# A change to a kernel

A Trainium2 kernel in Tile. Each change is traced through the code before it is run; then its result is given, and at the end why.

## The inputs

From the reference program:

~~~python
D_MODEL = 2048
BATCH = 1
SEQ = 256
DEPTH = 1
DEC_BATCH = 8
DEC_SEQ = 1
PAST_LEN = 256
PAGE_SIZE = 128
W_A = 2048
N_A_GROUPS = 8
A_GROUP = W_A // N_A_GROUPS
CHUNK = 128
W_B = 2048
N_B_BLOCKS = 16
B_BLOCK = W_B // N_B_BLOCKS
CONV_W = 4
C_RG = 8.0
N_HEADS = 16
HEAD_DIM = 128
N_KV = 4
N_IDX_HEADS = 16
IDX_DIM = 64
TOPK_MAX = 256
QBLOCK = 128
N_BRANCH = 3
EPS = 1e-6
SPLIT_SIZES = (W_A, W_A, W_A, W_B, W_B, N_HEADS * HEAD_DIM, N_KV * HEAD_DIM, N_KV * HEAD_DIM, N_IDX_HEADS * IDX_DIM, IDX_DIM, N_IDX_HEADS, N_HEADS * HEAD_DIM, N_BRANCH * D_MODEL)
N_IN = sum(SPLIT_SIZES)
kernel_name = 'hybrid_gmlp_rglru_dsa_decode_step'
_drawn_inputs = setup_inputs
def setup_inputs(seed: int = 0) -> dict:
    kit = iter(jax.random.split(jax.random.key(seed), 40))
    f32 = jnp.float32
    def nrm(shape, s=1.0):
        return jax.random.normal(next(kit), shape, f32) * s
    n_pages = PAST_LEN // PAGE_SIZE
    n_phys = (DEC_BATCH * n_pages * 5) // 4
    a_c = jax.random.uniform(next(kit), (DEPTH, W_B), f32, 0.9, 0.999)
    p = a_c ** (1.0 / C_RG)
    perm = jax.random.permutation(next(kit), n_phys)
    return {
        'x_prompt': nrm((BATCH, SEQ, D_MODEL)),
        'x_sample': nrm((DEC_BATCH, DEC_SEQ, D_MODEL)),
        'c_prompt': nrm((BATCH, D_MODEL)),
        'c_sample': nrm((DEC_BATCH, D_MODEL)),
        'cache_k': nrm((DEPTH, n_phys, PAGE_SIZE, N_KV, HEAD_DIM)),
        'cache_v': nrm((DEPTH, n_phys, PAGE_SIZE, N_KV, HEAD_DIM)),
        'cache_kidx': nrm((DEPTH, n_phys, PAGE_SIZE, IDX_DIM)),
        'state_conv': nrm((DEPTH, DEC_BATCH, CONV_W - 1, W_B)),
        'state_h': nrm((DEPTH, DEC_BATCH, W_B), 0.5),
        'page_table': perm[:DEC_BATCH * n_pages].reshape(DEC_BATCH, n_pages).astype(jnp.int32),
        'w_mod': nrm((DEPTH, D_MODEL, 3 * D_MODEL), 0.5 * D_MODEL ** -0.5),
        'b_mod': nrm((DEPTH, 3 * D_MODEL), 0.01),
        'g_pre': 1.0 + nrm((DEPTH, D_MODEL), 0.02),
        'w_in': nrm((DEPTH, D_MODEL, N_IN), D_MODEL ** -0.5),
        'g_v': 1.0 + nrm((DEPTH, W_A), 0.02),
        'w_s': nrm((DEPTH, N_A_GROUPS, CHUNK, CHUNK), CHUNK ** -0.5),
        'b_s': nrm((DEPTH, N_A_GROUPS, CHUNK), 0.01),
        'w_conv': nrm((DEPTH, CONV_W, W_B), CONV_W ** -0.5),
        'b_conv': nrm((DEPTH, W_B), 0.01),
        'w_rg_a': nrm((DEPTH, N_B_BLOCKS, B_BLOCK, B_BLOCK), B_BLOCK ** -0.5),
        'b_rg_a': nrm((DEPTH, W_B), 0.01),
        'w_rg_x': nrm((DEPTH, N_B_BLOCKS, B_BLOCK, B_BLOCK), B_BLOCK ** -0.5),
        'b_rg_x': nrm((DEPTH, W_B), 0.01),
        'lam': jnp.log(p) - jnp.log1p(-p),
        'w_pa': nrm((DEPTH, W_A, D_MODEL), W_A ** -0.5),
        'w_pb': nrm((DEPTH, W_B, D_MODEL), W_B ** -0.5),
        'w_pc': nrm((DEPTH, N_HEADS * HEAD_DIM, D_MODEL), (N_HEADS * HEAD_DIM) ** -0.5),
        'w_out': nrm((DEPTH, D_MODEL, D_MODEL), D_MODEL ** -0.5),
        'g_post': 1.0 + nrm((DEPTH, D_MODEL), 0.02),
    }
def setup_inputs(seed=0):
    import zlib
    import numpy as np
    out = dict(_drawn_inputs(seed))
    spreads = {}
    factors = {'g_pre': 2.709,
     'g_v': 7.583,
     'b_s': 8.0,
     'b_rg_a': 37.181,
     'b_rg_x': 26.454,
     'g_post': 23.345,
     'b_conv': 3.097}
    for name, (base, spread) in spreads.items():
        noise = np.random.default_rng([zlib.crc32(name.encode()), seed]).standard_normal(out[name].shape)
        drawn = base * np.exp(spread * noise) if base else spread * noise
        out[name] = jnp.asarray(drawn.astype(out[name].dtype))
    for name, factor in factors.items():
        out[name] = (out[name] * factor).astype(out[name].dtype)
    return out
~~~

## The kernel

This version passes the check below. Parts that the changes do not touch are left out, as marked.

~~~python
from collections import defaultdict
from contextlib import ExitStack
import concourse.bass as bass
import concourse.tile as tile
from concourse import mybir
from concourse._compat import with_exitstack
F32 = mybir.dt.float32
F32R = mybir.dt.float32r
I32 = mybir.dt.int32
AF = mybir.ActivationFunctionType
OP = mybir.AluOpType
PSUM = bass.MemoryType.PSUM
P = 128
D = 2048
KB = D // P
NP = 256
NS = 8
T = NP + NS
PAGES = 2
N_PHYS = 20
KEYS = 257
EPS = 1e-6
# ... lines 23 to 27 left out
U, VA, ZA, XB, ZB, Q, K, V, QI, KI, WI, ZC, GM = (
    0, 2048, 4096, 6144, 8192, 10240, 12288, 12800, 13312, 14336, 14400, 14416, 16464)
ORDER = [("ki", 0)]
ORDER += [("k", j) for j in range(4)] + [("v", j) for j in range(4)] + [("qi", j) for j in range(8)]
ORDER += [("va", j) for j in range(KB)] + [("q", j) for j in range(KB)] + [("zc", j) for j in range(KB)]
ORDER += [x for j in range(KB) for x in (("g2", j), ("pc", j))]
ORDER += [x for j in range(KB) for x in (("u", j), ("za", j))]
ORDER += [x for j in range(KB) for x in (("g0", j), ("pa", j))]
# ... lines 36 to 44 stand in the diff
    def __init__(self):
        self.at = defaultdict(list)
        self.now = 0
    def spawn(self, gen, delay=1):
        self.at[self.now + delay].append(gen)
    def run(self):
        for gen in self.at.pop(self.now, []):
            d = next(gen, None)
            if d is not None:
                self.at[self.now + d].append(gen)
        self.now += 1
    def drain(self):
        while self.at:
            self.run()
@with_exitstack
def trunk_kernel(ctx: ExitStack, tc: tile.TileContext, a: dict, o: dict):
    nc = tc.nc
    act, dve, pool, pe, sp = nc.scalar, nc.vector, nc.gpsimd, nc.tensor, nc.sync
    const = ctx.enter_context(tc.tile_pool(name="const", bufs=1))
    big = ctx.enter_context(tc.tile_pool(name="big", bufs=6))
    wpool = ctx.enter_context(tc.tile_pool(name="wpool", bufs=1))
# ... lines 66 to 69 left out
    def slot(name, dt=F32, shape=(P, KB, T)):
        return big.tile(list(shape), dt, name=name, tag="big")
    def w(name, n=T, bufs=12):
        return work.tile([P, n], F32, name=name, tag="w", bufs=bufs)
    def acc(name):
        return ps.tile([P, 512], F32, name=name, tag="acc", bufs=3)
    def pss(name):
        return ps.tile([P, 512], F32, name=name, tag="s", bufs=3)
    def pst(name):
        return ps.tile([P, 512], F32, name=name, tag="t", bufs=2)
    copy = lambda out, x, scale=1.0: act.activation(out, x, AF.Copy, scale=scale)
    mul = lambda out, x, y: dve.tensor_tensor(out, x, y, OP.mult)
    add = lambda out, x, y: dve.tensor_tensor(out, x, y, OP.add)
    sub = lambda out, x, y: dve.tensor_tensor(out, x, y, OP.subtract)
    stt = lambda out, x, s, y, p, q: dve.scalar_tensor_tensor(out, x, s, y, op0=p, op1=q)
    f32 = lambda x: x.bitcast(F32)
# ... lines 86 to 92 stand in the diff
    dve.memset(ones, 1.0)
    jp = const.tile([P, P], I32, name="jp")
    pool.iota(jp, pattern=[[1, P]], base=0, channel_multiplier=-1)
    ident = const.tile([P, P], F32, name="ident")
    dve.tensor_scalar(ident, jp, 0.0, None, op0=OP.is_equal)
    def prm(c, k, n=1):
        return par[:, c + k:c + k + n]
    mA = const.tile([P, KB, 9], F32, name="mA")
# ... lines 101 to 111 stand in the diff
    rowc = const.tile([P, 16], F32, name="rowc")
    st = par[:, C_SC:C_END].rearrange("p (k j b) -> p k j b", k=KB, j=3)
    h0 = par[:, C_SH:C_SC].rearrange("p (k b) -> p k b", k=KB)
    tch = w("tch")
    ctf = ct.rearrange("p k r -> p (k r)")
# ... lines 117 to 243 stand in the diff
    dve.tensor_copy(ptf, pti)
    pidx = ctile("pidx", [P, 2])
    pool.iota(pidx[:, 0:1], pattern=[[0, 1]], base=0, channel_multiplier=1, allow_small_or_imprecise_dtypes=True)
    pool.iota(pidx[0:64, 1:2], pattern=[[0, 1]], base=0, channel_multiplier=1, allow_small_or_imprecise_dtypes=True)
    pool.iota(pidx[64:P, 1:2], pattern=[[0, 1]], base=0, channel_multiplier=1, allow_small_or_imprecise_dtypes=True)
    rows = ctile("rows", [P, 5, 16], I32)
    rowf = ctile("rowf", [P, 16])
    dve.tensor_scalar(rowf, ptf, 128.0, pidx[:, 0:1], op0=OP.mult, op1=OP.add)
# ... lines 252 to 263 stand in the diff
    sel = ctile("sel", [NS, 4, 32])
    dve.memset(sel, 0.0)
    dve.tensor_scalar(sel[:, :, 0:8], sli.rearrange("p (c x) -> p c x", c=4), 0.0, None, op0=OP.is_equal)
    rep = ctile("rep", [16, NS, 16])
    dve.tensor_copy(rep, ident[0:16, None, 0:16].to_broadcast([16, NS, 16]))
    blk = ctile("blk", [P, NS])
    dve.memset(blk, 1.0)
    pool.affine_select(blk, blk, [[-16, NS]], OP.is_ge, 0.0, base=0, channel_multiplier=1)
    pool.affine_select(blk, blk, [[16, NS]], OP.is_ge, 0.0, base=15, channel_multiplier=-1)
    qipad = ctile("qipad", [P, 4, 64])
    pool.memset(qipad, 0.0)
    qpad = [ctile(f"qpad{i}", [P, 4, 64]) for i in range(2)]
# ... lines 276 to 281 stand in the diff
    vsb = ctile("vsb", [P, 512])
    wiT = ctile("wiT", [16, T])
    kiT = ctile("kiT", [P, T])
    wn = ctile("wn", [P, 2, 16])
    wsel = ctile("wsel", [P, NS])
    score = ctile("score", [P, 384])
# ... lines 288 to 302 stand in the diff
            pe.transpose(p[:, c * 16:c * 16 + 16], wiT[:, c * P:(c + 1) * P], ident[0:16, 0:16])
        pe.matmul(p[:, 32:32 + NS], rep.rearrange("p b h -> p (b h)"), wiT[:, NP:T], start=True, stop=True,
                  skip_group_check=True)
# ... lines 306 to 322 stand in the diff
            pe.transpose(p[:, c * P:(c + 1) * P], vt[:, c * P:(c + 1) * P], ident)
        pe.transpose(p[0:NS, 256:384], vt[:, NP:T], ident)
        dve.tensor_copy(vn[:, :, j * P:(j + 1) * P], p[:, 0:256].rearrange("p (c d) -> p c d", c=2))
        dve.tensor_copy(vs8[:, j * P:(j + 1) * P], p[0:NS, 256:384])
        if j == 3:
            yield 2
            p = pst("vsP")
            pe.matmul(p, sel.rearrange("b c r -> b (c r)"), vs8, start=True, stop=True)
            copy(vsb, p)
    def post_qi(j, src):
        qi = w("qi")
        copy(qi, src)
        qs = qi[:, NP:T].rearrange("p (c s) -> p c s", c=4)
        for e in range(2):
            for s in range(2):
                pool.tensor_copy(qipad[64 * e:64 * e + 64, :, 48 * s + 2 * j + e],
# ... lines 339 to 347 left out
        for e in range(2):
# ... lines 349 to 351 left out
            for c, (lo, hi) in enumerate(((0, P), (P, 384))):
                if hd == 0:
                    dve.tensor_scalar(score[:, lo:hi], r[:, lo:hi], wn[:, c, 0:1], None, op0=OP.mult)
                else:
                    stt(score[:, lo:hi], r[:, lo:hi], wn[:, c, hd:hd + 1], score[:, lo:hi], OP.mult, OP.add)
        if j == 7:
            tasks.spawn(top_k(), 1)
    def causal(x, fill):
        pool.affine_select(x[:, 0:P], x[:, 0:P], [[-1, P]], OP.is_ge, fill, base=0, channel_multiplier=1)
        pool.affine_select(x[:, P:384], x[:, P:384], [[-1, NP]], OP.is_ge, fill, base=P, channel_multiplier=1)
    def top_k():
        causal(score, FILL)
        p = pss("slP")
# ... lines 365 to 371 stand in the diff
        yield 1
        p = pst("ssP")
        pe.matmul(p[0:NS, 0:KEYS], wsel, sr[:, 0:KEYS], start=True, stop=True)
        copy(ss, p[0:NS, 0:KEYS])
        mx = [ctile(f"mx{i}", [P, 8]) for i in range(3)]
        for r in range(TOPK // 8):
# ... lines 378 to 392 stand in the diff
        pe.matmul(p[:, 0:KEYS], sel.rearrange("b c r -> b (c r)"), ss, start=True, stop=True)
        copy(biasr, p[:, 0:KEYS])
    def post_va(j, src):
        if j == 0:
            S["vA"] = slot("vA", shape=(P, 2, D))
# ... lines 398 to 400 left out
        act.activation(s, g, AF.Square)
        if j == 0:
            pool.tensor_copy(sqacc, s)
# ... lines 404 to 416 stand in the diff
                          skip_group_check=True)
            pe.matmul(p[:, 2:2 + NS], ones, sqacc[:, NP:T], start=True, stop=True, skip_group_check=True)
# ... lines 419 to 442 stand in the diff
        p = pss("sP")
        pe.matmul(p[:, 0:P], qt[:, 0:P], kT[:, n, 0:P], start=True, stop=True, skip_group_check=True)
        pe.matmul(p[:, P:384], qt[:, P:NP], kT[:, n, 0:NP], start=True, stop=True, skip_group_check=True)
# ... lines 446 to 458 stand in the diff
        pe.matmul(p[:, P:NP], vn[:, 1, n * P:(n + 1) * P], et[:, NP:384], start=False, stop=True,
                  skip_group_check=True)
        copy(S["oc"][:, h, 0:NP], p[:, 0:NP])
    def softmax(e, parts):
        m = ctile("sm", [P, 8], bufs=4)
        for i, (s, b, lo, hi) in enumerate(parts):
            dve.tensor_tensor_reduce(out=e[:, lo:hi], in0=s, in1=b, op0=OP.add, op1=OP.max, scale=1.0,
                                     scalar=FILL, accum_out=m[:, i:i + 1])
        k = len(parts)
        dve.tensor_scalar(m[:, 2:2 + k], m[:, 0:k], -SCALE, None, op0=OP.mult)
        for i, (s, b, lo, hi) in enumerate(parts):
            act.activation(e[:, lo:hi], e[:, lo:hi], AF.Exp, bias=m[:, 2 + i:3 + i], scale=SCALE,
                           accum_out=m[:, 4 + i:5 + i])
# ... lines 472 to 495 stand in the diff
        yield 1
        p = pst("spT")
        for i in range(2):
            pe.transpose(p[:, i * P:(i + 1) * P], e[:, i * P:(i + 1) * P], ident)
# ... lines 500 to 502 left out
        yield 1
        p = pst("soP")
        first = True
        for s in range(2):
            for g in range(PAGES):
                for c in range(4):
                    pe.matmul(p[32 * c:32 * c + 32, 0:P], ppad[n % 2][:, g, c, 32 * s:32 * s + 32],
# ... lines 510 to 515 stand in the diff
        p = pst("soT")
        pe.transpose(p[:, 0:P], so[:, 0:P], ident)
# ... lines 518 to 525 stand in the diff
        if scale == 1.0:
            sub(al[:, j, :], x, f32(ah[:, j, :]))
        else:
            stt(al[:, j, :], x, scale, f32(ah[:, j, :]), OP.mult, OP.subtract)
    def operands(j):
        if j == 0:
            S["ah"] = slot("ah", F32R)
            S["al"] = slot("al", F32R)
    def silu2(src):
        t = w("tz")
        act.activation(t, src, AF.Tanh, scale=0.5)
        d = w("dz")
        stt(d, t, 1.0, src, OP.add, OP.mult)
# ... lines 539 to 546 stand in the diff
        hi_lo(j, x)
    G = {}
    def post_g(j, src):
# ... lines 550 to 552 left out
        yield
    def post_pc(j, src):
        if j == 0:
            S["mg"] = slot("mg")
        stt(S["mg"][:, j, :], G.pop(j), 1.0, src, OP.add, OP.mult)
        return
        yield
# ... lines 560 to 604 left out
    def post_xb(j, src):
# ... lines 606 to 628 left out
        stt(ti, ti, 1.0, xc, OP.add, OP.mult)
        a2 = w("a2")
        pool.tensor_tensor(a2, aa, aa, OP.mult)
        stt(th, a2, 1.0, th, OP.add, OP.mult)
        yield 1
        act.activation(th, th, AF.Sqrt, scale=0.25)
        mul(ti, ti, th)
        h = w("h")
        dve.tensor_tensor_scan(h[:, 0:NP], aa[:, 0:NP], ti[:, 0:NP], 0.0, OP.mult, OP.add)
        mul(h[:, NP:T], aa[:, NP:T], h0[:, j, :])
        add(h[:, NP:T], h[:, NP:T], ti[:, NP:T])
        pool.tensor_copy(hout[:, j, :], h[:, NP - 1:T])
        yield 1
        x = w("hx")
# ... lines 643 to 650 stand in the diff
        yield
    def post_out(j, src):
        if j == 0:
# ... lines 654 to 665 stand in the diff
        yield
    POST = dict(ki=post_ki, k=post_k, v=post_v, qi=post_qi, va=post_va, q=post_q, zc=post_zc, g2=post_g, pc=post_pc,
                u=post_u, za=post_za, g0=post_g, pa=post_pa, xb=post_xb, zb=post_zb, g1=post_g1, pb=post_pb,
                out=post_out)
    def start_a():
        phase.close()
        ab = phase.enter_context(tc.tile_pool(name="branches", bufs=1))
        S["wsT"] = ab.tile([P, 8, P], F32, name="wsT")
        S["bsb"] = ab.tile([P, 8, P], F32, name="bsb")
        sp.dma_start(S["wsT"], a["wsT"])
        sp.dma_start(S["bsb"].rearrange("p g i -> p (g i)"),
                     bass.AP(tensor=a["bs"].tensor, offset=0, ap=[[0, P], [1, 1024]]))
        sp.dma_start(rowc, bass.AP(tensor=a["bs"].tensor, offset=1024, ap=[[0, P], [1, 16]]))
# ... lines 679 to 685 left out
    def log_sigmoid(ab, out, x):
# ... lines 687 to 690 left out
        dve.tensor_scalar(t[1], t[0], 2.0, None, op0=OP.add)
        dve.reciprocal(t[1], t[1])
        mul(t[0], t[0], t[1])
        mul(t[1], t[0], t[0])
        last = 19
        dve.tensor_scalar(t[2], t[1], 1.0 / last, 1.0 / (last - 2), op0=OP.mult, op1=OP.add)
        for d in range(last - 4, 0, -2):
            mul(t[2], t[2], t[1])
            dve.tensor_scalar(t[2], t[2], 1.0 / d, None, op0=OP.add)
        mul(t[2], t[2], t[0])
        dve.tensor_scalar(t[3], x, 0.0, 4.0, op0=OP.min, op1=OP.mult)
        stt(out, t[2], -8.0, t[3], OP.mult, OP.add)
    def start_b():
        S["wrg"] = slot("wrg", shape=(P, 2, KB, P))
        sp.dma_start(S["wrg"], a["wrg"])
# ... lines 706 to 720 stand in the diff
        early = j < EARLY
        if early or k0 == 0:
# ... lines 723 to 737 stand in the diff
                copy(pj, c[:, 0:T])
            elif not last:
                add(pj, c[:, 0:T], pj)
# ... lines 741 to 758 stand in the diff
    import numpy as np
# ... lines 760 to 779 stand in the diff
    c = np.concatenate([i["c_prompt"], i["c_sample"]], 0)
    par = np.concatenate([feat(v).reshape(P, -1) for v in (
        i["g_pre"][0], i["g_v"][0], i["g_post"][0], i["b_mod"][0].reshape(3, D), i["b_conv"][0], i["w_conv"][0],
        i["b_rg_a"][0], i["b_rg_x"][0], i["lam"][0])] + [
# ... lines 784 to 790 stand in the diff
        cv=i["cache_v"][0].transpose(2, 0, 1, 3).reshape(-1, P),
        cidx=i["cache_kidx"][0].transpose(0, 2, 1).reshape(-1, P),
        wsT=i["w_s"][0].transpose(2, 0, 1),
        bs=np.concatenate([i["b_s"][0].reshape(-1), i["w_s"][0, :, 0, 0], i["b_s"][0, :, 0]])[None],
        wrg=np.stack([i["w_rg_a"][0], i["w_rg_x"][0]]).transpose(2, 0, 1, 3))
    return {k: np.ascontiguousarray(v) for k, v in ins.items()}
OUTS = dict(y=(P, KB, T), k=(P, 4, T), v=(4, P, T), ki=(64, T), conv=(P, KB, 27), h=(P, KB, 9), gv=(P, KB, NS))
def _build(nc, ins):
    a = {n: nc.dram_tensor(f"in_{n}", v.shape, mybir.dt.from_np(v.dtype), kind="ExternalInput").ap()
         for n, v in ins.items()}
    o = {n: nc.dram_tensor(f"out_{n}", s, F32, kind="ExternalOutput").ap() for n, s in OUTS.items()}
    with tile.TileContext(nc) as tc:
        trunk_kernel(tc, a, o)
def _results(r):
    import numpy as np
    y, k, v, ki, conv, h, gv = (np.asarray(r[f"out_{n}"]) for n in OUTS)
    def rows(x):
# ... lines 808 to 810 left out
    vt = v.transpose(2, 0, 1)
    kit = ki.T
    cv = conv.transpose(2, 1, 0).reshape(27, D)
# ... lines 814 to 828 left out
~~~

## The check

Each version is built for the chip and then run in the instruction-level simulator with its race detector on. The run must end, and the outputs must be finite and agree with the reference within bounds. A version can fail by a data race, a semaphore race, a deadlock, NaN or inf, wrong values, a read of memory that it has not written, or a refusal by the build. The simulator fills memory that was never written with NaN and refuses most reads of bytes that still belong to an earlier tile. Tile gives a tile its slot at its first write; tiles of one tag take their slots in the order in which the code first writes them, while other ready work may be reordered; a deadlock over slots is found when the kernel is built.

## Change 1, to the kernel above

~~~diff
--- before.py
+++ after.py
@@ -36,9 +36,42 @@
 ORDER += [x for j in range(KB) for x in (("xb", j), ("zb", j))]
 ORDER += [("g1", j) for j in range(KB)] + [("pb", j) for j in range(KB)] + [("out", j) for j in range(KB)]
 EARLY = 32
-PIECES = 4
+PIECES = [(0, 1), (1, 2), (3, 2), (5, 2), (7, 1), (8, 4), (12, 4)]
+GATES = [(0, 8), (8, 8)]
 NRAW = 6
 AHEAD = 2
+MOD_BY = 22
+def _mods():
+    out, off = [], 0
+    for width in [256 * nk for _, nk in PIECES] + [128 * nk for _, nk in GATES]:
+        per = max(1, 1024 // width)
+        out.append([])
+        for k in range(0, KB, per):
+            out[-1].append((width, list(range(k, k + per)), off))
+            off += width * per * P
+    return out
+MODS = _mods()
+def _stream():
+    items, n = [("m", 0, i) for i in range(len(MODS[0]))], 0
+    for q, (k0, nk) in enumerate(PIECES):
+        ms = [("m", q + 1, i) for i in range(len(MODS[q + 1]))] if q + 1 < len(PIECES) else []
+        done = 0
+        for j in range(0, EARLY, 8 // nk):
+            while done < len(ms) and done * MOD_BY <= j * len(ms):
+                items.append(ms[done])
+                done += 1
+            items.append(("w", n, [(x, k0, nk) for x in range(j, j + 8 // nk)]))
+            n += 1
+        assert done == len(ms)
+    gate = [("m", q, i) for q in range(len(PIECES), len(MODS)) for i in range(len(MODS[q]))]
+    for j in range(EARLY, len(ORDER)):
+        for k0 in (0, 8):
+            items.append(("w", n, [(j, k0, 8)]))
+            n += 1
+            if gate and ORDER[j][0] in ("u", "za"):
+                items.append(gate.pop(0))
+    return items
+STREAM = _stream()
 C_GPRE, C_GV, C_GPOST, C_BMOD, C_BCONV, C_WCONV, C_BA, C_BX, C_LAM, C_SH, C_SC, C_END = (
     0, 16, 32, 48, 96, 112, 176, 192, 208, 224, 352, 736)
 class Tasks:
@@ -86,7 +119,6 @@
     ct = const.tile([P, KB, 9], F32, name="ct")
     sp.dma_start(ct.rearrange("p k r -> p (k r)"), a["cT"])
     par = const.tile([P, C_END], F32, name="par")
-    sp.dma_start(par, a["par"])
     cpad = const.tile([P, KB, 32], F32, name="cpad")
     pool.memset(cpad, 0.0)
     ones = const.tile([P, P], F32, name="ones")
@@ -101,11 +133,8 @@
     mB = const.tile([P, KB, 9], F32, name="mB")
     mG = const.tile([P, KB, 9], F32, name="mG")
     bsc1 = const.tile([P, KB], F32, name="bsc1")
-    dve.tensor_scalar(bsc1, prm(C_BMOD, KB, KB), 1.0, None, op0=OP.add)
     hb = const.tile([P, 2 * KB], F32, name="hb")
-    dve.tensor_scalar(hb, prm(C_BA, 0, 2 * KB), 0.5, None, op0=OP.mult)
     sqacc = const.tile([P, T], F32, name="sqacc")
-    rs = const.tile([P, T], F32, name="rs")
     vsr = const.tile([P, KB, NS], F32, name="vsr")
     convo = const.tile([P, KB, 27], F32, name="convo")
     hout = const.tile([P, KB, 9], F32, name="hout")
@@ -117,127 +146,9 @@
     act.activation(tch[:, :KB * 9], ctf, AF.Tanh, scale=0.5)
     stt(ctf, tch[:, :KB * 9], 1.0, ctf, OP.add, OP.mult)
     dve.tensor_scalar(cpad[:, :, 0:9], ct, 0.5, None, op0=OP.mult)
-    def unit(j, k0, nk):
-        return ("w", j, k0, nk)
-    items = [("m", 0, k) for k in range(KB)]
-    KP = KB // PIECES
-    for q in range(PIECES):
-        m = 0
-        for j in range(EARLY):
-            while q + 1 < PIECES and m < KB and m * 29 <= j * KB:
-                items.append(("m", q + 1, m))
-                m += 1
-            items.append(unit(j, q * KP, KP))
-        if q + 1 < PIECES:
-            items += [("m", q + 1, k) for k in range(m, KB)]
-    gate = [("m", PIECES + i // KB, i % KB) for i in range(2 * KB)]
-    for j in range(EARLY, len(ORDER)):
-        for k0 in (0, 8):
-            items.append(unit(j, k0, 8))
-            if gate and j > EARLY:
-                items.append(gate.pop(0))
-    RAW = {}
-    def load(i):
-        if i >= len(items):
-            return
-        it = items[i]
-        r = RAW[i] = wpool.tile([P, 8 * P], F32, name="raw", tag="raw", bufs=NRAW)
-        if it[0] == "m":
-            sp.dma_start(r, a["wmod"][it[1], it[2]])
-        else:
-            _, j, k0, nk = it
-            sp.dma_start(r[:, :nk * P], a["wall"][j, :, k0 * P:(k0 + nk) * P])
-    SPLIT = {}
-    n_split = [0]
-    def split_to(last):
-        while n_split[0] <= min(last, len(items) - 1) and len(SPLIT) <= AHEAD:
-            i = n_split[0]
-            n_split[0] += 1
-            if items[i][0] == "m":
-                continue
-            n = items[i][3] * P
-            r = RAW.pop(i)
-            wh = wpool.tile([P, 8 * P], F32R, name="wh", tag="wh", bufs=AHEAD + 1)
-            wl = wpool.tile([P, 8 * P], F32R, name="wl", tag="wl", bufs=AHEAD + 1)
-            copy(wh[:, :n], r[:, :n])
-            sub(wl[:, :n], r[:, :n], f32(wh[:, :n]))
-            SPLIT[i] = (wh, wl)
-    for i in range(4):
-        load(i)
-    xr = slot("xr")
-    for i in range(2):
-        sp.dma_start(xr[:, 8 * i:8 * i + 8, :], a["xT"][:, 8 * i:8 * i + 8, :])
-    for i in range(4, NRAW):
-        load(i)
-    loaded = NRAW
-    ssq = pss("ssq")
-    for k in range(KB):
-        s = w("xsq")
-        act.activation(s, xr[:, k, :], AF.Square)
-        pe.matmul(ssq[:, :T], ones, s, start=k == 0, stop=k == KB - 1)
-    def rstd(out, x):
-        n = out.shape[1]
-        v, t = w("nv")[:, 0:n], w("nt")[:, 0:n]
-        dve.tensor_scalar(v, x, 1.0 / D, EPS, op0=OP.mult, op1=OP.add)
-        act.activation(out, v, AF.Sqrt)
-        dve.reciprocal(out, out)
-        mul(t, out, out)
-        stt(t, t, -0.5, v, OP.mult, OP.mult)
-        stt(out, t, 1.5, out, OP.add, OP.mult)
-    rstd(rs, ssq[:, :T])
-    for k in range(KB):
-        mul(xr[:, k, :], xr[:, k, :], rs)
-    hh = slot("hh", F32R)
-    hl = slot("hl", F32R)
-    part = [slot("part0"), slot("part1")]
-    tasks = Tasks()
     cp = phase.enter_context(tc.tile_pool(name="attn", bufs=1))
     def ctile(name, shape, dt=F32, bufs=1):
         return cp.tile(list(shape), dt, name=name, tag=name, bufs=bufs)
-    MOD = {}
-    def mod_item(i):
-        _, q, k = items[i]
-        if k == 0:
-            MOD[q] = pst("pmod")
-        r = RAW.pop(i)
-        for g in range(4):
-            pe.matmul(MOD[q][32 * g:32 * g + 32, 0:256], cpad[:, k, :], r[:, g * 256:(g + 1) * 256],
-                      start=k == 0, stop=k == KB - 1, skip_group_check=True)
-        if k == KB - 1:
-            if q < PIECES:
-                mod_piece(q)
-            else:
-                mod_gate(q - PIECES)
-    def mod_turn(q):
-        ms = w("ms")
-        copy(ms[:, 0:256], MOD.pop(q)[:, 0:256])
-        pt = pss("modT")
-        for b in range(2):
-            pe.transpose(pt[:, b * P:(b + 1) * P], ms[:, b * P:(b + 1) * P], ident)
-        return pt[:, 0:256].rearrange("p (b g r) -> p b g r", b=2, g=4)
-    def by_k(x, g):
-        return x.rearrange("p (g b) r -> p b g r", g=g)
-    def by_k1(x, g):
-        return x.rearrange("p (g b) -> p b g", g=g)[:, :, :, None].to_broadcast([P, 2, g, 9])
-    def mod_piece(q):
-        pt = mod_turn(q)
-        k0 = q * KP
-        ks = slice(k0, k0 + KP)
-        add(by_k(mB[:, ks, :], 2), pt[:, :, 0:2, 0:9], by_k1(prm(C_BMOD, k0, KP), 2))
-        add(by_k(mA[:, ks, :], 2), pt[:, :, 2:4, 0:9], by_k1(bsc1[:, ks], 2))
-        mul(mA[:, ks, :], mA[:, ks, :], prm(C_GPRE, k0, KP)[:, :, None].to_broadcast([P, KP, 9]))
-        for k in range(k0, k0 + KP):
-            h = w("h_")
-            mul(h[:, NP:T], xr[:, k, NP:T], mA[:, k, 1:9])
-            add(h[:, NP:T], h[:, NP:T], mB[:, k, 1:9])
-            dve.tensor_scalar(h[:, 0:NP], xr[:, k, 0:NP], mA[:, k, 0:1], mB[:, k, 0:1], op0=OP.mult, op1=OP.add)
-            copy(hh[:, k, :], h)
-            sub(hl[:, k, :], h, f32(hh[:, k, :]))
-    def mod_gate(q):
-        pt = mod_turn(PIECES + q)
-        ks = slice(8 * q, 8 * q + 8)
-        add(by_k(mG[:, ks, :], 4), pt[:, :, :, 0:9], by_k1(prm(C_BMOD, 2 * KB + 8 * q, 8), 4))
-        mul(mG[:, ks, :], mG[:, ks, :], prm(C_GPOST, 8 * q, 8)[:, :, None].to_broadcast([P, 8, 9]))
     pti = ctile("pti", [P, 16], I32)
     sp.dma_start(pti, bass.AP(tensor=a["pt"].tensor, offset=0, ap=[[0, P], [1, 16]]))
     ptf = ctile("ptf", [P, 16])
@@ -252,12 +163,6 @@
     for n in range(4):
         dve.tensor_scalar(rows[:, n, :], rowf, float(n * N_PHYS * P), None, op0=OP.add)
     dve.tensor_scalar(rows[:, 4, :], ptf, 64.0, pidx[:, 1:2], op0=OP.mult, op1=OP.add)
-    kix = slot("kix", shape=(P, NS, KEYS))
-    for b in range(NS):
-        for g in range(PAGES):
-            i = b * PAGES + g
-            pool.indirect_dma_start(out=kix[:, b, g * P:(g + 1) * P], out_offset=None, in_=a["cidx"],
-                                    in_offset=bass.IndirectOffsetOnAxis(ap=rows[:, 4, i:i + 1], axis=0))
     sli = ctile("sli", [NS, 32], I32)
     pool.iota(sli.rearrange("p (c s h) -> p c s h", c=4, s=2), pattern=[[-2, 4], [-1, 2], [0, 4]], base=0,
               channel_multiplier=1)
@@ -276,6 +181,192 @@
     ppad = [ctile(f"ppad{i}", [P, PAGES, 4, 64]) for i in range(2)]
     for x in (*qpad, *ppad):
         pool.memset(x, 0.0)
+    items = STREAM
+    order = list(range(len(items)))
+    m0 = len(MODS[0])
+    first = [i for i in order if items[i][0] == "w"][:1]
+    order = [i for i in order if i not in first]
+    order[m0 - 1:m0 - 1] = first
+    RAW = {}
+    S = {}
+    rawx = slot("rawx", shape=(P, 4, 8 * P))
+    free = [(wpool.tile([P, 8 * P], F32, name=f"raw{n}"), True) for n in range(NRAW)]
+    free += [(rawx[:, n, :], False) for n in range(4)]
+    lent = max(n for n, i in enumerate(order) if items[i][0] == "m" and items[i][1] < len(PIECES))
+    def room(n):
+        if n > lent:
+            free[:] = [x for x in free if x[1]]
+        return n < len(items) and len(free) > 0
+    def load(n):
+        i = order[n]
+        it = items[i]
+        RAW[i] = free.pop(0)
+        r = RAW[i][0]
+        if it[0] == "m":
+            width, ks, off = MODS[it[1]][it[2]]
+            n = width * len(ks)
+            sp.dma_start(r[:, :n], bass.AP(tensor=a["wmod"].tensor, offset=off, ap=[[n, P], [1, n]]))
+        else:
+            sp.dma_start(r, a["wall"][it[1]])
+    def used(i):
+        free.append(RAW.pop(i))
+        return free[-1][0]
+    SPLIT = {}
+    n_split = [0]
+    def split_ahead():
+        while len(SPLIT) <= (1 if loaded <= lent else AHEAD):
+            i = n_split[0]
+            if i < len(items) and items[i][0] == "m":
+                n_split[0] += 1
+                continue
+            if i not in RAW:
+                return
+            n_split[0] += 1
+            r = used(i)
+            wh = wpool.tile([P, 8 * P], F32R, name="wh", tag="wh", bufs=AHEAD + 1)
+            wl = wpool.tile([P, 8 * P], F32R, name="wl", tag="wl", bufs=AHEAD + 1)
+            copy(wh, r)
+            sub(wl, r, f32(wh))
+            SPLIT[i] = (wh, wl)
+    def rstd(out, x):
+        n = out.shape[1]
+        v, t = w("nv")[:, 0:n], w("nt")[:, 0:n]
+        dve.tensor_scalar(v, x, 1.0 / D, EPS, op0=OP.mult, op1=OP.add)
+        act.activation(out, v, AF.Sqrt)
+        dve.reciprocal(out, out)
+        mul(t, out, out)
+        stt(t, t, -0.5, v, OP.mult, OP.mult)
+        stt(out, t, 1.5, out, OP.add, OP.mult)
+    def rstd_rows(sums):
+        p = pss("rsP")
+        for c, lo in enumerate((0, P, T - P)):
+            for i, x in enumerate(sums):
+                pe.matmul(p[:, c:c + 1], x[:, lo:lo + P], ones[:, 0:1], start=i == 0, stop=i == len(sums) - 1,
+                          skip_group_check=True)
+        r, dg = w("rr")[:, 0:3], w("dg")
+        rstd(r, p[:, 0:3])
+        dve.tensor_scalar(dg[:, 0:P], ident, r[:, 0:1], None, op0=OP.mult)
+        dve.tensor_scalar(dg[:, P:NP], ident, r[:, 1:2], None, op0=OP.mult)
+        dve.tensor_scalar(dg[:, NP:T], ident[:, P - NS:P], r[:, 2:3], None, op0=OP.mult)
+        yield
+        p = pss("rbP")
+        pe.matmul(p[:, 0:T], ones, dg, start=True, stop=True)
+        yield p[:, 0:T]
+    xr = slot("xr")
+    for i in range(4):
+        sp.dma_start(xr[:, 4 * i:4 * i + 4, :], a["xT"][:, 4 * i:4 * i + 4, :])
+    loaded = 0
+    while room(loaded):
+        load(loaded)
+        loaded += 1
+        if loaded == 2:
+            sp.dma_start(par[:, 0:C_SH], a["par"][:, 0:C_SH])
+        if loaded == m0 + 6:
+            sp.dma_start(par[:, C_SH:C_END], a["par"][:, C_SH:C_END])
+    act.activation(w("warm")[:, 0:1], ones[:, 0:1], AF.Sqrt)
+    sums = [sqacc, w("sqacc2")]
+    for k in range(KB):
+        s = w("xsq")
+        act.activation(sums[k] if k < 2 else s, xr[:, k, :], AF.Square)
+        if k > 1:
+            add(sums[k % 2], sums[k % 2], s)
+    def norm_x():
+        rows = rstd_rows(sums)
+        next(rows)
+        yield
+        r = next(rows)
+        for k in range(KB):
+            if k in (PIECES[1][0], PIECES[2][0]):
+                yield
+            mul(xr[:, k, :], xr[:, k, :], r)
+    norm = norm_x()
+    dve.tensor_scalar(bsc1, prm(C_BMOD, KB, KB), 1.0, None, op0=OP.add)
+    dve.tensor_scalar(hb, prm(C_BA, 0, 2 * KB), 0.5, None, op0=OP.mult)
+    hh = slot("hh", F32R)
+    hl = slot("hl", F32R)
+    part = [slot("part0"), slot("part1")]
+    tasks = Tasks()
+    MOD = {}
+    done_h = set()
+    def groups_of(q):
+        width = MODS[q][0][0]
+        groups = min(4, width // P)
+        return groups, width // groups
+    def mod_item(i):
+        _, q, m = items[i]
+        width, ks, _ = MODS[q][m]
+        groups, n = groups_of(q)
+        if m == 0:
+            MOD[q] = pst("pmod")
+        r = used(i)
+        for x, k in enumerate(ks):
+            for g in range(groups):
+                c = x * width + g * n
+                pe.matmul(MOD[q][32 * g:32 * g + 32, 0:n], cpad[:, k, :], r[:, c:c + n],
+                          start=k == 0, stop=k == KB - 1, skip_group_check=True)
+        if m == len(MODS[q]) - 1:
+            if q == 0:
+                for _ in mod_piece(q):
+                    pass
+                next(norm)
+                next(norm, None)
+            elif q < len(PIECES):
+                tasks.spawn(mod_piece(q), 0)
+                if q == len(PIECES) - 1:
+                    gather_kix()
+            else:
+                tasks.spawn(mod_gate(q - len(PIECES)), 1)
+    def mod_turn(q, ms):
+        n = groups_of(q)[1]
+        pt = pss("modT")
+        for b in range(n // P):
+            pe.transpose(pt[:, b * P:(b + 1) * P], ms[:, b * P:(b + 1) * P], ident)
+        return pt[:, 0:n].rearrange("p (b g r) -> p b g r", b=n // P, g=4)
+    def mod_rows(q):
+        n = groups_of(q)[1]
+        ms = w("ms")
+        copy(ms[:, 0:n], MOD.pop(q)[:, 0:n])
+        return ms
+    def by_k(x, g):
+        return x.rearrange("p (g b) r -> p b g r", g=g)
+    def by_k1(x, g):
+        b = x.shape[1] // g
+        return x.rearrange("p (g b) -> p b g", g=g)[:, :, :, None].to_broadcast([P, b, g, 9])
+    def mod_piece(q):
+        k0, nk = PIECES[q]
+        pt = mod_turn(q, mod_rows(q))
+        ks = slice(k0, k0 + nk)
+        g = groups_of(q)[0] // 2
+        add(by_k(mB[:, ks, :], g), pt[:, :, 0:g, 0:9], by_k1(prm(C_BMOD, k0, nk), g))
+        add(by_k(mA[:, ks, :], g), pt[:, :, g:2 * g, 0:9], by_k1(bsc1[:, ks], g))
+        mul(mA[:, ks, :], mA[:, ks, :], prm(C_GPRE, k0, nk)[:, :, None].to_broadcast([P, nk, 9]))
+        hs = {}
+        for k in range(k0, k0 + nk + 1):
+            if k < k0 + nk:
+                h = hs[k] = w("h_")
+                mul(h[:, NP:T], xr[:, k, NP:T], mA[:, k, 1:9])
+                add(h[:, NP:T], h[:, NP:T], mB[:, k, 1:9])
+                dve.tensor_scalar(h[:, 0:NP], xr[:, k, 0:NP], mA[:, k, 0:1], mB[:, k, 0:1], op0=OP.mult, op1=OP.add)
+            if k > k0:
+                copy(hh[:, k - 1, :], hs[k - 1])
+                sub(hl[:, k - 1, :], hs[k - 1], f32(hh[:, k - 1, :]))
+                done_h.add(k - 1)
+            yield 1
+    def mod_gate(q):
+        k0, nk = GATES[q]
+        ms = mod_rows(len(PIECES) + q)
+        yield 1
+        pt = mod_turn(len(PIECES) + q, ms)
+        ks = slice(k0, k0 + nk)
+        add(by_k(mG[:, ks, :], 4), pt[:, :, :, 0:9], by_k1(prm(C_BMOD, 2 * KB + k0, nk), 4))
+        mul(mG[:, ks, :], mG[:, ks, :], prm(C_GPOST, k0, nk)[:, :, None].to_broadcast([P, nk, 9]))
+    def gather_kix():
+        kix = S["kix"] = slot("kix", shape=(P, NS, KEYS))
+        for b in range(NS):
+            for g in range(PAGES):
+                i = b * PAGES + g
+                pool.indirect_dma_start(out=kix[:, b, g * P:(g + 1) * P], out_offset=None, in_=a["cidx"],
+                                        in_offset=bass.IndirectOffsetOnAxis(ap=rows[:, 4, i:i + 1], axis=0))
     kT = ctile("kT", [P, 4, T])
     vn = ctile("vn", [P, 2, 512])
     vs8 = ctile("vs8", [NS, 512])
@@ -288,15 +379,14 @@
     bias = ctile("bias", [P, 384])
     ss = ctile("ss", [NS, KEYS])
     biasr = ctile("biasr", [P, KEYS])
-    S = {}
     def at(name, n=384, bufs=4):
         return cp.tile([P, n], F32, name=name, tag="at", bufs=bufs)
     def post_ki(j, src):
         copy(wiT, src[0:16])
         copy(kiT[64:P, :], src[64:P])
         sp.dma_start(kiT[0:64, :], kiT[64:P, :])
-        sp.dma_start(o["ki"], kiT[64:P, :])
-        pool.tensor_copy(kix[64:P, :, 256], kiT[64:P, NP:T])
+        pool.dma_start(o["ki"], kiT[64:P, :])
+        pool.tensor_copy(S["kix"][64:P, :, 256], kiT[64:P, NP:T])
         yield 1
         p = pst("wiP")
         for c in range(2):
@@ -306,17 +396,17 @@
         dve.tensor_scalar(wn.rearrange("p c h -> p (c h)"), p[:, 0:32], 1.0 / 32, None, op0=OP.mult)
         stt(wsel, p[:, 32:32 + NS], 1.0 / 32, blk, OP.mult, OP.mult)
         yield 2
-        pool.tensor_copy(kix[0:64, :, 256], kiT[0:64, NP:T])
+        pool.tensor_copy(S["kix"][0:64, :, 256], kiT[0:64, NP:T])
     def post_k(j, src):
         copy(kT[:, j, :], src)
         if j == 3:
-            sp.dma_start(o["k"], kT)
+            pool.dma_start(o["k"], kT)
         return
         yield
     def post_v(j, src):
         vt = w("vt")
         copy(vt, src)
-        sp.dma_start(o["v"][j], vt)
+        pool.dma_start(o["v"][j], vt)
         yield 1
         p = pst("vP")
         for c in range(2):
@@ -365,7 +455,7 @@
         for s in range(2):
             for c in range(4):
                 b = 2 * c + s
-                pe.matmul(p[32 * c:32 * c + 32, 0:KEYS], qipad[:, c, 32 * s:32 * s + 32], kix[:, b, :],
+                pe.matmul(p[32 * c:32 * c + 32, 0:KEYS], qipad[:, c, 32 * s:32 * s + 32], S["kix"][:, b, :],
                           start=s == 0, stop=s == 1, skip_group_check=True)
         sr = at("srelu")
         act.activation(sr[:, 0:KEYS], p[:, 0:KEYS], AF.Relu)
@@ -378,15 +468,19 @@
             for i, x in enumerate((score[:, P:384], score[:, 0:P])):
                 dve.max(mx[i], x)
                 dve.match_replace(x, mx[i], x, TAKEN)
-            yield 1
+            yield 2
         dve.tensor_scalar(bias, score, -3.35e38, MASKED, op0=OP.is_gt, op1=OP.mult)
         causal(bias, MASKED)
+        S["gk"] = slot("gk", shape=(P, 2, NS, KEYS))
+        S["gv"] = slot("gv", shape=(P, 2, NS * PAGES, P))
+        for n in range(2):
+            gather(n, "gk")
+            gather(n, "gv")
         yield 1
         for r in range(TOPK // 8):
             dve.max(mx[2][0:NS], ss)
             dve.match_replace(ss, mx[2][0:NS], ss, TAKEN)
-            if r % 2:
-                yield 1
+            yield 1
         dve.tensor_scalar(ss, ss, -3.35e38, MASKED, op0=OP.is_gt, op1=OP.mult)
         yield 1
         p = pst("brP")
@@ -404,13 +498,13 @@
         else:
             pool.tensor_tensor(sqacc, sqacc, s, OP.add)
         pool.tensor_copy(vsr[:, j, :], g[:, NP:T])
-        yield 1
+        yield 2
         p = pst("vaP")
         for c in range(2):
             pe.transpose(p[:, c * P:(c + 1) * P], g[:, c * P:(c + 1) * P], ident)
-        dve.tensor_copy(S["vA"][:, :, j * P:(j + 1) * P], p[:, 0:256].rearrange("p (c d) -> p c d", c=2))
+        copy(S["vA"][:, :, j * P:(j + 1) * P], p[:, 0:256].rearrange("p (c d) -> p c d", c=2))
         if j == KB - 1:
-            yield 1
+            yield 56
             p = pst("vnP")
             for c in range(2):
                 pe.matmul(p[:, c:c + 1], sqacc[:, c * P:(c + 1) * P], ones[:, 0:1], start=True, stop=True,
@@ -419,24 +513,21 @@
             r = const.tile([P, 10], F32, name="vrs")
             rstd(r, p[:, 0:10])
             for c in range(2):
+                yield 1
                 dve.tensor_scalar(S["vA"][:, c, :], S["vA"][:, c, :], r[:, c:c + 1], None, op0=OP.mult)
+            yield 1
             mul(vsr, vsr, r[:, None, 2:10].to_broadcast([P, KB, NS]))
             mul(vsr, vsr, prm(C_GV, 0, KB)[:, :, None].to_broadcast([P, KB, NS]))
-            sp.dma_start(o["gv"], vsr)
+            pool.dma_start(o["gv"], vsr)
     def post_q(h, src):
         n, hh4 = divmod(h, 4)
         if h == 0:
             S["oc"] = slot("oc")
-            S["gk"] = slot("gk", shape=(P, 2, NS, KEYS))
-            S["gv"] = slot("gv", shape=(P, 2, NS * PAGES, P))
-        if hh4 == 0:
-            for m in (0, 1) if n == 0 else ():
-                gather(m)
         qt = w("qt")
         copy(qt, src)
         qs = qt[:, NP:T].rearrange("p (c s) -> p c s", c=4)
         for s in range(2):
-            pool.tensor_copy(qpad[n % 2][:, :, 36 * s + hh4], qs[:, :, s])
+            dve.tensor_copy(qpad[n % 2][:, :, 36 * s + hh4], qs[:, :, s])
         if hh4 == 3:
             tasks.spawn(sample(n), 3)
         yield 1
@@ -446,13 +537,13 @@
         yield 1
         e = at("e")
         m = softmax(e, [(p[:, 0:P], bias[:, 0:P], 0, P), (p[:, P:384], bias[:, P:384], P, 384)])
-        yield 1
+        yield 2
         p = pst("pT")
         for i in range(3):
             pe.transpose(p[:, i * P:(i + 1) * P], e[:, i * P:(i + 1) * P], ident)
         et = at("et")
         copy(et, p[:, 0:384])
-        yield 1
+        yield 2
         p = pst("oP")
         pe.matmul(p[:, 0:NP], vn[:, 0, n * P:(n + 1) * P], et[:, 0:NP], start=True, stop=False,
                   skip_group_check=True)
@@ -472,24 +563,24 @@
         dve.reciprocal(m[:, 6:6 + k], m[:, 4:4 + k])
         for i, (s, b, lo, hi) in enumerate(parts):
             dve.tensor_scalar(e[:, lo:hi], e[:, lo:hi], m[:, 6 + i:7 + i], None, op0=OP.mult)
-    def gather(n):
+    def gather(n, what):
         for b in range(NS):
             for g in range(PAGES):
                 i = b * PAGES + g
-                off = bass.IndirectOffsetOnAxis(ap=rows[:, n, i:i + 1], axis=0)
-                pool.indirect_dma_start(out=S["gk"][:, n % 2, b, g * P:(g + 1) * P], out_offset=None,
-                                        in_=a["ck"], in_offset=off)
-                pool.indirect_dma_start(out=S["gv"][:, n % 2, i, :], out_offset=None, in_=a["cv"],
-                                        in_offset=off)
+                to = S["gk"][:, n % 2, b, g * P:(g + 1) * P] if what == "gk" else S["gv"][:, n % 2, i, :]
+                pool.indirect_dma_start(out=to, out_offset=None, in_=a["ck" if what == "gk" else "cv"],
+                                        in_offset=bass.IndirectOffsetOnAxis(ap=rows[:, n, i:i + 1], axis=0))
     def sample(n):
         gk, gv = S["gk"], S["gv"]
-        pool.tensor_copy(gk[:, n % 2, :, 256], kT[:, n, NP:T])
+        dve.tensor_copy(gk[:, n % 2, :, 256], kT[:, n, NP:T])
         yield 1
         p = pss("ssP")
         for s in range(2):
             for c in range(4):
                 pe.matmul(p[32 * c:32 * c + 32, 0:KEYS], qpad[n % 2][:, c, 32 * s:32 * s + 32],
                           gk[:, n % 2, 2 * c + s, :], start=s == 0, stop=s == 1, skip_group_check=True)
+        if n < 2:
+            gather(n + 2, "gk")
         yield 1
         e = at("se")
         softmax(e, [(p[:, 0:KEYS], biasr, 0, KEYS)])
@@ -510,6 +601,8 @@
                               gv[:, n % 2, (2 * c + s) * PAGES + g, :], start=first, stop=s == 1 and g == 1,
                               skip_group_check=True)
                 first = False
+        if n < 2:
+            gather(n + 2, "gv")
         so = at("so")
         stt(so[:, 0:P], vsb[:, n * P:(n + 1) * P], e[:, 256:257], p[:, 0:P], OP.mult, OP.add)
         yield 1
@@ -518,8 +611,6 @@
         for h in range(4):
             dve.tensor_copy(S["oc"][:, 4 * n + h, NP:T].rearrange("p (c s) -> p c s", c=4),
                             p[:, 0:P].rearrange("p (c s h) -> p c s h", c=4, s=8)[:, :, 0:2, h])
-        if n + 2 < 4:
-            gather(n + 2)
     def hi_lo(j, x, scale=1.0, pair=None):
         ah, al = pair or (S["ah"], S["al"])
         copy(ah[:, j, :], x, scale)
@@ -539,8 +630,8 @@
         return d
     def post_zc(j, src):
         d = silu2(src)
-        if j < 4:
-            yield 8 - 2 * j
+        if j < 8:
+            yield 8 - j
         operands(j)
         x = w("xc_")
         stt(x, S["oc"][:, j, :], 0.5, d, OP.mult, OP.mult)
@@ -643,8 +734,8 @@
         stt(x, h, 0.5, G.pop(j), OP.mult, OP.mult)
         hi_lo(j, x)
         if j == KB - 1:
-            sp.dma_start(o["conv"], convo)
-            sp.dma_start(o["h"], hout)
+            pool.dma_start(o["conv"], convo)
+            pool.dma_start(o["h"], hout)
     def post_zb(j, src):
         G[j] = silu2(src)
         return
@@ -654,12 +745,12 @@
             S["o"] = slot("o")
             S["x"] = slot("x")
             sp.dma_start(S["x"], a["xT"])
-        s = w("osq")
+            act.activation(w("warm")[:, 0:1], ones[:, 0:1], AF.Sqrt)
+        s = sqacc if j == 0 else w("osq")
         act.activation(s, src, AF.Square)
-        if j == 0:
-            pool.tensor_copy(sqacc, s)
-        else:
+        if 0 < j < KB - 1:
             pool.tensor_tensor(sqacc, sqacc, s, OP.add)
+        S["osq"] = s
         dve.tensor_scalar(S["o"][:, j, 0:NP], src[:, 0:NP], mG[:, j, 0:1], None, op0=OP.mult)
         mul(S["o"][:, j, NP:T], src[:, NP:T], mG[:, j, 1:9])
         return
@@ -706,15 +797,7 @@
     BEFORE = {("pc", 8): start_a, ("pa", 2): start_b}
     RHS = dict(pc="a", pa="a", pb="a", out="m")
     ACC = {}
-    for i, it in enumerate(items):
-        while loaded < min(len(items), i + NRAW):
-            load(loaded)
-            loaded += 1
-        split_to(i + NRAW // 2)
-        if it[0] == "m":
-            mod_item(i)
-            continue
-        _, j, k0, nk = it
+    def product(j, k0, nk, wh, wl):
         kind, f = ORDER[j]
         if k0 == 0 and (kind, f) in BEFORE:
             BEFORE[kind, f]()
@@ -723,15 +806,14 @@
             ACC[j] = acc("acc")
         c = ACC[j]
         xh, xl = {None: (hh, hl), "a": (S.get("ah"), S.get("al")), "m": (S.get("mh"), S.get("ml"))}[RHS.get(kind)]
-        wh, wl = SPLIT.pop(i)
         last = k0 + nk == KB
+        assert RHS.get(kind) or done_h.issuperset(range(k0, k0 + nk))
         for kk in range(nk):
             k = k0 + kk
             for n, (x, y) in enumerate(((wh, xh), (wh, xl), (wl, xh))):
                 pe.matmul(c[:, 0:T], x[:, kk * P:(kk + 1) * P], y[:, k, :],
                           start=n == 0 and (kk == 0 if early else k == 0),
                           stop=n == 2 and (kk == nk - 1 if early else k == KB - 1))
-        tasks.run()
         if early:
             pj = part[j // KB][:, j % KB, :]
             if k0 == 0:
@@ -741,18 +823,40 @@
             else:
                 x = w("sum")
                 add(x, c[:, 0:T], pj)
-                tasks.spawn(POST[kind](f, x), 0)
+                tasks.spawn(POST[kind](f, x), 1)
         elif last:
-            tasks.spawn(POST[kind](f, c[:, 0:T]), 0)
+            tasks.spawn(POST[kind](f, c[:, 0:T]), 1)
+        tasks.run()
+    for i, it in enumerate(items):
+        while room(loaded):
+            load(loaded)
+            loaded += 1
+        if i in (0, 2):
+            next(norm)
+        if i >= m0:
+            split_ahead()
+        if it[0] == "m":
+            mod_item(i)
+            continue
+        wh, wl = SPLIT.pop(i)
+        col = 0
+        for j, k0, nk in it[2]:
+            product(j, k0, nk, wh[:, col:col + nk * P], wl[:, col:col + nk * P])
+            col += nk * P
     tasks.drain()
-    p = pss("endP")
-    pe.matmul(p[:, 0:T], ones, sqacc, start=True, stop=True)
-    rstd(rs, p[:, 0:T])
-    for q in range(4):
-        ks = slice(4 * q, 4 * q + 4)
+    _, rp = rstd_rows([sqacc, S["osq"]])
+    rs = w("rs")
+    copy(rs, rp)
+    lo, parts = 0, []
+    for eng, n in ((pool, 2), (dve, 3), (dve, 3), (pool, 2), (dve, 2), (dve, 2), (pool, 1), (dve, 1)):
+        parts.append((eng, slice(lo, lo + n), n))
+        lo += n
+    assert lo == KB
+    for eng, ks, n in parts:
         x = S["o"][:, ks, :]
-        mul(x, x, rs[:, None, :].to_broadcast([P, 4, T]))
-        add(x, x, S["x"][:, ks, :])
+        r = rs if eng is pool else rp
+        eng.tensor_tensor(x, x, r[:, None, :].to_broadcast([P, n, T]), OP.mult)
+        eng.tensor_tensor(x, x, S["x"][:, ks, :], OP.add)
         sp.dma_start(o["y"][:, ks, :], x)
     phase.close()
 def _layout(i):
@@ -760,20 +864,29 @@
     cols = dict(u=U, va=VA, za=ZA, xb=XB, zb=ZB, q=Q, k=K, v=V, qi=QI, zc=ZC, g0=GM, g1=GM + D, g2=GM + 2 * D)
     mats = dict(pa="w_pa", pb="w_pb", pc="w_pc", out="w_out")
     w_in = i["w_in"][0]
-    wall = np.zeros((len(ORDER), P, KB, P), np.float32)
+    wall = np.zeros((sum(x[0] == "w" for x in STREAM), P, 8, P), np.float32)
+    tiles = {}
     for n, (kind, j) in enumerate(ORDER):
         if kind == "ki":
+            t = np.zeros((KB, P, P), np.float32)
             v = w_in.reshape(KB, P, -1)
-            wall[n, :, :, 0:16] = v[:, :, WI:WI + 16].transpose(1, 0, 2)
-            wall[n, :, :, 64:P] = v[:, :, KI:KI + 64].transpose(1, 0, 2)
-            continue
-        m, c = (i[mats[kind]][0], j * P) if kind in mats else (w_in, cols[kind] + j * P)
-        wall[n] = m[:, c:c + P].reshape(KB, P, P).transpose(1, 0, 2)
+            t[:, :, 0:16] = v[:, :, WI:WI + 16]
+            t[:, :, 64:P] = v[:, :, KI:KI + 64]
+        else:
+            m, c = (i[mats[kind]][0], j * P) if kind in mats else (w_in, cols[kind] + j * P)
+            t = m[:, c:c + P].reshape(KB, P, P)
+        tiles[n] = t
+    for kind, n, blocks in STREAM:
+        if kind == "w":
+            at = 0
+            for j, k0, nk in blocks:
+                wall[n, :, at:at + nk] = tiles[j][k0:k0 + nk].transpose(1, 0, 2)
+                at += nk
     wm = i["w_mod"][0].reshape(KB, P, 3, D)
-    f = D // PIECES
-    pieces = [np.concatenate([wm[:, :, 0, q * f:(q + 1) * f], wm[:, :, 1, q * f:(q + 1) * f]], 2) for q in range(PIECES)]
-    pieces += [wm[:, :, 2, h * 1024:(h + 1) * 1024] for h in range(2)]
-    wmod = np.stack(pieces)
+    cols_of = [np.concatenate([wm[:, :, t, k0 * P:(k0 + nk) * P] for t in (0, 1)], 2) for k0, nk in PIECES]
+    cols_of += [wm[:, :, 2, k0 * P:(k0 + nk) * P] for k0, nk in GATES]
+    wmod = np.concatenate([np.concatenate([v[k] for k in ks], 1).reshape(-1)
+                           for v, loads in zip(cols_of, MODS) for _, ks, _ in loads])[None]
     def feat(x):
         return np.moveaxis(x.reshape(x.shape[:-1] + (KB, P)), -1, 0)
     x = np.concatenate([i["x_prompt"][0], i["x_sample"][:, 0]], 0)
@@ -784,7 +897,7 @@
         feat(i["state_h"][0]).transpose(0, 2, 1).reshape(P, -1),
         feat(i["state_conv"][0]).transpose(0, 3, 2, 1).reshape(P, -1)], 1)
     ins = dict(
-        wall=wall.reshape(len(ORDER), P, D), wmod=wmod, par=par,
+        wall=wall.reshape(-1, P, 8 * P), wmod=wmod, par=par,
         xT=feat(x).transpose(0, 2, 1), cT=feat(c).transpose(0, 2, 1).reshape(P, -1),
         pt=i["page_table"].reshape(1, -1),
         ck=i["cache_k"][0].transpose(2, 0, 3, 1).reshape(-1, P),
~~~

### Trace

1. Hunks, in the diff's order:
- a. `PIECES` becomes 7 uneven pieces; `MODS` and `STREAM` are new.
- b. The `par` DMA and the `bsc1`/`hb` writes move later; `rs` leaves `const`.
- c. The old stream code goes, with `ssq` and the early `kix` gather.
- d. New loader: six fixed `raw` tiles plus `rawx` (tag `big`); `rstd_rows` (tag `s`); `norm_x`; generator `mod_piece`; `gather_kix`.
- e. Output DMAs move to `pool`; `kix` becomes `S["kix"]`.
- f. `top_k` allocates `gk` and `gv`; yields change.
- g. `post_va` yields 2 and 56; `post_q` and `sample` change engines; the gathers split.
- h. `post_zc` delay; `post_out` sums.
- i. `product`, the main loop, spawn delay 1; the tail on `pool` and `dve`.
- j. Host layout.

2. Load counts. Widths are 256, 512, 512, 512, 256, 1024, 1024, so `per` is 4, 2, 2, 2, 4, 1, 1 and the loads number 4, 8, 8, 8, 4, 16, 16. `m0` = 4. Does `assert done == len(ms)` hold? For q=0, j runs 0, 8, 16, 24 with 8 loads; the last needs 7·22=154 ≤ 24·8=192. For q=3: 66 ≤ 28·4. For q=4: 330 ≤ 24·16=384. It holds, and the last load of piece q+1 stands before the last "w" item of piece q.

3. `order`. Items 0..3 are "m", item 4 is `("m",1,0)`, item 5 is the first "w". `order` is 0,1,2,5,3,4,6,… With ten buffers the prologue loads items 0..9. `loaded == m0 + 6` is 10 and is met on the last trip, so both halves of `par` are loaded before `bsc1` is traced.

4. Six raw tiles with names `raw0`..`raw5` get separate default tags in a `bufs=1` pool. Reuse is a rewrite of the same tile. `used(i)` returns the buffer to `free`, its readers are traced at once, and the next `load` comes a trip later. Tile orders that write after those reads. Does an item get processed unloaded? Loading is in item order beyond item 5. At most ten (later six) buffers are outstanding, and `split_ahead` splits the current item whenever it is in `RAW`. Each processed item has freed its buffer, so item i is loaded by trip i.

5. `norm` steps. At i=0: `next(rows)` runs, writing `dg`. At i=2: `rbP` is written and k=0 is multiplied; the yield comes at k=1. At i=3, `mod_piece(0)` reads `xr[:, 0]`, already scaled. `next(norm)` does k=1,2, and `next(norm, None)` does 3..15. Tag `s` holds `rsP`, `rbP`, `modT`: three of three, and `rsP` is finished. `rbP` columns 256..263 take `ident[:, 120:128]` times `r[:, 2]`, whose chunk starts at token 136; partition 120 is token 256. The index matches.

6. `mod_rows(0)`. `groups_of(0)` gives groups = min(4, 256//128) = 2 and n = 128. The matmuls write `MOD[q][32 * g:32 * g + 32, 0:n]` for g = 0, 1: partitions 0..63 of a fresh `pst("pmod")`. Then `copy(ms[:, 0:n], MOD.pop(q)[:, 0:n])` reads all 128 partitions. Who wrote partitions 64..127 under that tile? No printed line does: there is no memset and no other matmul into `MOD[0]`. The removed code ran `for g in range(4)` and filled every partition. `ms = w("ms")` is [128, 264], so the slice `ms[:, 0:n]` confirms a 128-partition operand.

7. Which bytes are these? This `pmod` is the first tile of tag `t` in the program: `rstd_rows` uses `pss`, and the posts come later. Partitions 64..127 of that bank were never written by anything. The ScalarE copy therefore reads unwritten PSUM, which the check lists as a failure. If the simulator only supplies its NaN fill here, `ms[64:128]` is NaN and goes into `pe.transpose(pt[:, 0:128], ms[:, 0:128], ident)`. The adds use `pt[:, :, 0:g, 0:9]` and `pt[:, :, g:2 * g, 0:9]` with g = 1, which are columns 0..8 and 32..40, from partitions below 64. Whether a NaN spreads through a transpose, the Trainium skill does not say; its page "TensorE: Matmul & The Clock Gate" describes the transpose as a matmul against the identity.

8. The same width recurs at q=4, piece (7,1). Its `pmod` is the fifth tile of tag `t` (two buffers); no post has run yet, since posts start in piece 6. Both slots were filled on all 128 partitions, columns 0..127, by the four-group pieces 1..3. `MOD[4]` writes only partitions 0..63, and the copy reads 64..127, bytes that still belong to an earlier `pmod`. The simulator refuses such a read. So even if the q=0 read passes as NaN, the q=4 read is refused on every schedule.

9. Could the build stop earlier? The `done_h` assert: the last load of piece 1 precedes the j=24 item, which has 8 products and thus 8 runs; `mod_piece(1)` needs 3. Piece 2 ends at done=7: 154 ≤ 8j gives j=20, leaving 12 runs. Piece 5 ends at j=24 of q=4, with 8 runs for 5 steps. Piece 6 ends at 330 ≤ 16j, j=22, with 10 runs for 5. The assert holds throughout.

10. Tag `big`, six buffers: `rawx`, `xr`, `hh`, `hl`, `part0`, `part1` fill them. `kix` needs a release. `lent` is the last piece load, and no load beyond it uses `rawx`. `xr` frees after `mod_piece(6)`, `rawx` after its last read; neither needs `kix`, which is first read in `top_k`. `vA` comes at j=17 of the last piece and takes the other freed slot. `gk` and `gv` come in `top_k`, spawned near run 19; 32 rounds at `yield 2` put them near run 84, past the early phase, with `part0`/`part1` free. `oc` arrives at the first `q` post and needs `part0`, freed after j=15. `part1` frees after j=31, `gk` takes it, and `gv` would need `kix`'s slot, read in the first step of `top_k`. The count fits. The `post_q` timing against `bias` is next.

11. `bias` is written near last-piece run 84. The `ORDER` index of `("q", 0)` is 1+4+4+8+16 = 33. The last piece gives 32 runs and j=32, 33 two each, so `post_q(0)` starts near run 36 and its softmax reads `bias` near run 38. That is before the write at about run 84 in program order. `TOPK` is defined in lines left out, and 32 rounds assumes 256. At 16 rounds or more the read still precedes the write, a second unwritten read; the round count cannot be settled from the printed lines. It comes after steps 7 and 8 in any case.

12. Space. `rawx` is 16384 bytes per partition against 16·264·4 = 16896 for the tag, so no growth. `wpool` keeps six raw and three each of `wh`, `wl`.

13. Tail legality. `r = rs if eng is pool else rp` keeps GpSimd off PSUM. `_, rp = rstd_rows(...)` unpacks two yields. In `post_out`, j=15 stays in `S["osq"]` and is summed by the second accumulating matmul. The `pool` DMAs copy fp32 to fp32 from SBUF. In `rsP` each column's group closes before the next starts, and a start clears bits only, as the Trainium skill's "PSUM — Partial Sum Buffer" states, so columns 0..2 keep their data.

14. Weighing. No build refusal shows in the printed lines, though the slot counts for tag `w` depend on omitted code. The first fault is the full-partition copy of a two-group `pmod`: unwritten bytes at q=0, an earlier tile's bytes at q=4, both certain on every schedule. A NaN report at q=0 is the next likeliest form. The forecast is a refused read of memory that the tile has not written.

Verdict before the run: it reads memory that it has not written, or goes out of bounds (chance of passing: 6 in 100).

### Result

The version read memory that it had not written, or went out of bounds.

~~~text
RuntimeError: Attempt to read data for psum tensor pmod_248 (id: 2) accessed memory that's partially uninitialized
~~~

## Trying a fix

Steps 6 and 7 found this fault: `pmod_248` in the message is a `pmod` with two groups, filled on partitions 0..63 and copied on all 128. The repair carries the written row count through the copy and the transposes, which covers piece (7, 1) of step 8 too.

~~~diff
--- before.py
+++ after.py
@@ -318,13 +318,15 @@
                 tasks.spawn(mod_gate(q - len(PIECES)), 1)
     def mod_turn(q, ms):
-        n = groups_of(q)[1]
+        groups, n = groups_of(q)
+        m = 32 * groups
         pt = pss("modT")
         for b in range(n // P):
-            pe.transpose(pt[:, b * P:(b + 1) * P], ms[:, b * P:(b + 1) * P], ident)
+            pe.transpose(pt[:, b * P:b * P + m], ms[0:m, b * P:(b + 1) * P], ident[0:m, 0:m])
         return pt[:, 0:n].rearrange("p (b g r) -> p b g r", b=n // P, g=4)
     def mod_rows(q):
-        n = groups_of(q)[1]
+        groups, n = groups_of(q)
+        m = 32 * groups
         ms = w("ms")
-        copy(ms[:, 0:n], MOD.pop(q)[:, 0:n])
+        copy(ms[0:m, 0:n], MOD.pop(q)[0:m, 0:n])
         return ms
     def by_k(x, g):
~~~

With two groups the copy and transpose use 64 written rows, and the adds read columns 0..8 and 32..40 of the 64 columns that the transpose writes. Four groups keep 128 rows. No tile is added. The risk is a fault hidden behind this one: a `bias` read before its write if `TOPK` is large, or a slot cycle in tag `w`. The earlier version, which also had to write `bias` first, makes a small `TOPK` likely, so passing is favoured. Chance of passing: 77 in 100.

The patched version passed the check.

The pass confirms that limiting the copy and the transposes to `m` rows removes the refused read; no run tested the edits to `mod_rows` and `mod_turn` apart, and the patched version was not run on a chip. It is a cure: the unwritten rows are no longer read, no order is added and nothing of the change is given up. The forecast's small `TOPK` was a guess at left-out lines; the pass shows no `bias` fault behind the first.

## Why change 1 failed

The deciding rule comes from the message: a PSUM read that covers unwritten bytes is refused. The Trainium skill's "PSUM — Partial Sum Buffer" differs: unwritten bytes keep old data and stay readable. Before the change, `for g in range(4)` protected the full copy.

On a chip the stale rows map to unused columns 64..127. Whether a stale NaN spreads through the transpose into used columns was not run.

The trace in hindsight. Step 6 decided it. The message settles step 7's doubt: the read is refused, not passed on as NaN. Step 8's fault at q=4 was not reached by the failing run; the same edits remove it.

Steps 10 and 11 rested on a guess for the left-out `TOPK`. "`bias` is written near last-piece run 84" is false: the patched version keeps these `top_k` and `post_q` lines and passes, so the write precedes the softmax near run 38. From a start near run 20, with one `yield 1` before the first round and two runs a round, that allows about 8 rounds at most, not 32. The second unwritten read does not exist. Step 10's "near run 84" for `gk` and `gv` falls likewise, to run 38 or earlier. They are then first written before `oc`, whose first write follows that softmax, so step 10's slot order, with `oc` ahead of `gk` and `gv`, is false too.

To carry over. When a change makes the number of partitions that the matmuls write depend on a width, compare the partitions written at each width with the partition range of every later read of that PSUM tile and of the tile it is copied to.
